# A change to a kernel

A Trainium2 kernel in raw Bass. Each change is traced through the code before it is run; then its result is given, and at the end why.

## The inputs

From the reference program:

~~~python
D_MODEL = 1024
BATCH = 1
SEQ = 512
DEPTH = 2
N_A_LAYERS = DEPTH // 2
N_B_LAYERS = DEPTH - N_A_LAYERS
CONV_WIDTH = 31
D_FF = 2816
FFN_CONV_WIDTH = 3
N_HEADS = 8
HEAD_DIM = 64
V_DIM = 2 * HEAD_DIM
Q_BLOCK = 128
EPS = 1e-6
NEG_INF = -1e30
kernel_name = "yoco_conformer_diffattn_convffn"
_drawn_inputs = setup_inputs
def setup_inputs(seed: int = 0) -> dict:
    key = jax.random.key(seed)
    ks = iter(jax.random.split(key, 40))
    def nrm(shape, scale):
        return jax.random.normal(next(ks), shape, jnp.float32) * scale
    def gain(shape):
        return 1.0 + 0.05 * jax.random.normal(next(ks), shape, jnp.float32)
    na, nbl, d = N_A_LAYERS, N_B_LAYERS, D_MODEL
    qk_width = N_HEADS * 2 * HEAD_DIM
    v_width = N_HEADS * V_DIM
    return {
        "x": nrm((BATCH, SEQ, d), 1.0),
        "conv_norm_g": gain((na, d)),
        "conv_pw1_w": nrm((na, d, 2 * d), d ** -0.5),
        "conv_pw1_b": nrm((na, 2 * d), 0.02),
        "conv_dw_w": nrm((na, CONV_WIDTH, d), CONV_WIDTH ** -0.5),
        "conv_dw_b": nrm((na, d), 0.02),
        "conv_ln_g": gain((na, d)),
        "conv_ln_b": nrm((na, d), 0.02),
        "conv_pw2_w": nrm((na, d, d), d ** -0.5),
        "conv_pw2_b": nrm((na, d), 0.02),
        "kv_norm_g": gain((d,)),
        "w_k": nrm((d, qk_width), d ** -0.5),
        "w_v": nrm((d, v_width), d ** -0.5),
        "k_norm_g": gain((HEAD_DIM,)),
        "attn_norm_g": gain((nbl, d)),
        "w_q": nrm((nbl, d, qk_width), d ** -0.5),
        "q_norm_g": gain((nbl, HEAD_DIM)),
        "lambda_q1": nrm((nbl, HEAD_DIM), 0.1),
        "lambda_k1": nrm((nbl, HEAD_DIM), 0.1),
        "lambda_q2": nrm((nbl, HEAD_DIM), 0.1),
        "lambda_k2": nrm((nbl, HEAD_DIM), 0.1),
        "subln_g": gain((nbl, V_DIM)),
        "w_o": nrm((nbl, v_width, d), v_width ** -0.5),
        "ffn_norm_g": gain((DEPTH, d)),
        "ffn_w_in": nrm((DEPTH, d, 2 * D_FF), d ** -0.5),
        "ffn_dw_w": nrm((DEPTH, FFN_CONV_WIDTH, 2 * D_FF), FFN_CONV_WIDTH ** -0.5),
        "ffn_dw_b": nrm((DEPTH, 2 * D_FF), 0.02),
        "ffn_w_out": nrm((DEPTH, D_FF, d), D_FF ** -0.5),
    }
def setup_inputs(seed=0):
    import zlib
    import numpy as np
    out = dict(_drawn_inputs(seed))
    spreads = {}
    factors = {'conv_ln_b': 2.674,
     'k_norm_g': 3.409,
     'attn_norm_g': 3.393,
     'q_norm_g': 2.799,
     'lambda_k1': 4.885,
     'lambda_q2': 5.458,
     'lambda_k2': 8.0,
     'ffn_dw_b': 2.812}
    for name, (base, spread) in spreads.items():
        noise = np.random.default_rng([zlib.crc32(name.encode()), seed]).standard_normal(out[name].shape)
        drawn = base * np.exp(spread * noise) if base else spread * noise
        out[name] = __import__('jax').numpy.asarray(drawn.astype(out[name].dtype))
    for name, factor in factors.items():
        out[name] = (out[name] * factor).astype(out[name].dtype)
    return out
~~~

## The kernel

This version passes the check below. Parts that the changes do not touch are left out, as marked.

~~~python
import math
from contextlib import ExitStack, contextmanager
import numpy as np
import concourse.bass as bass
from concourse import mybir
F32 = mybir.dt.float32
F32R = mybir.dt.float32r
BF16 = mybir.dt.bfloat16
ALU = mybir.AluOpType
ACT = mybir.ActivationFunctionType
AX_X = mybir.AxisListType.X
P = 128
D = 1024
SEQ = 512
KT = D // P
TB = SEQ // P
TAPS = 31
D_FF = 2816
FT = D_FF // P
FTAPS = 3
HEADS = 8
HD = 64
VD = 2 * HD
EPS = 1e-6
NEG = -1e30
LAM_INIT = 0.8 - 0.6 * math.exp(-0.3)
RING = 2
SLOT = KT * 2 * P
TILE0 = 2
# ... lines 30 to 32 left out
PE_TILES = [4, 5, 6, 7]
# ... lines 34 to 37 left out
BAND = (TAPS + 2) * HD
# ... lines 39 to 46 left out
PARAM_AT = {}
N_PARAMS = 0
for _name, _width in PARAM_WIDTHS:
    PARAM_AT[_name] = N_PARAMS
    N_PARAMS += _width
def unit_plan():
    first, widths = {}, []
    def phase(name, count, width=SLOT):
        first[name] = len(widths)
        widths.extend([width] * count)
    def ffn(layer):
        for c, tiles in enumerate(CHUNKS):
# ... lines 59 to 68 left out
FIRST, WIDTHS, STARTS = unit_plan()
UNITS = len(WIDTHS)
SETS = [[3], [2, 0], [1]]
# ... lines 72 to 76 left out
def component(h, n, c):
    return 8 * h + 2 * PLACE[SETS[n][0]] + (c + 1) * len(SETS[n])
SLOTS = [["turn K"], [], ["turn C"], ["turn Q"], ["output"], ["score A"], ["norm output"], ["score B"],
# ... lines 80 to 89 stand in the diff
        dense(*(divmod(i, 24) if i < 24 * GROUPS else (GROUPS, i - 24 * GROUPS)))
        if i >= LEAD:
# ... lines 92 to 102 left out
        self.engine, self.semaphore, self.base, self.count = engine, semaphore, 0, 0
    def mark(self, instruction):
        instruction.then_inc(self.semaphore, 1)
        self.count += 1
        return self.count
    def wait(self, count):
        self.engine.wait_ge(self.semaphore, self.base + count)
    @contextmanager
    def loop(self, times, each):
        before = self.base + self.count
# ... lines 113 to 116 left out
        self.base, self.count = before + each * times, 0
def trunk(nc, x_t, stream, params, lambdas, out_t):
    with ExitStack() as ctx:
        def sb(name, shape, dtype=F32):
            return ctx.enter_context(nc.sbuf_tensor(name, shape, dtype))
        def sem(name):
            return ctx.enter_context(nc.semaphore(name))
        HOME = 2048
        top = -(-nc.sbuf_base // HOME) * HOME
        def put(name, at, shape, dtype=F32):
            size = 2 if dtype == BF16 else 4
            end = at + -(-math.prod(shape[1:]) * size // 64) * 64
            return nc.alloc_sbuf_tensor_at(name, shape, dtype, offset=at)[(slice(None),) * len(shape)], end
        x, at = put("x", top, [P, KT, SEQ])
        xg_hi, at = put("xg_hi", at, [P, KT, SEQ], F32R)
        xg_lo, at = put("xg_lo", at, [P, KT, SEQ], F32R)
# ... lines 133 to 144 stand in the diff
        act_lo, area = put("act_lo", at, [P, KT, SEQ], F32R)
        eps = small[:, 0:1]
        gq8 = small[:, 1:2]
        gsub = small[:, 2:3]
        neg_lam = small[:, 3:4]
        lam_sum = small[:, 4:6]
        lam_exp = small[:, 6:8]
        rs_t = small[:, 8:12]
# ... lines 153 to 167 stand in the diff
        ms, own_area = put("ms", at, [P, SEQ])
        UP = SEQ + FTAPS - 1
        ffn_u, at = put("ffn_u", own_area, [P, 4, UP])
        ffn_t, at = put("ffn_t", at, [P, 4, SEQ])
        CP = SEQ + TAPS - 1
        conv_u, at = put("conv_u", conv_area, [P, KT, CP])
        u2, at = put("u2", at, [P, BANDS, PHASE_COLS])
        assert at <= area
        conv_a, at = put("conv_a", own_area, [P, 2, SEQ])
        conv_b, at = put("conv_b", at, [P, SEQ])
        conv_c, at = put("conv_c", at, [P, KT, SEQ])
        ln_sq, at = put("ln_sq", at, [P, 2, SEQ])
        band_sb, at = put("band_sb", at, [P, 2 * SLOT])
        zeros = band_sb[:, 2 * SLOT - BAND:2 * SLOT]
        neg_mean = conv_a[:, 0, :]
        lam_in, at = put("lam_in", at, [P, 4, HD])
        lam_prod, at = put("lam_prod", at, [P, 2, HD])
        v_hi, at = put("v_hi", area, [P, 2, TB, 2 * VD], F32R)
        v_lo, at = put("v_lo", at, [P, 2, TB, 2 * VD], F32R)
        k_sb, at = put("k_sb", at, [P, 2, TB, 2 * P])
        q_sb, at = put("q_sb", at, [P, 2, TB, 2 * P])
        kq_sq, at = put("kq_sq", at, [P, TB, 2 * P])
        kT_hi, at = put("kT_hi", at, [P, SEQ], F32R)
        kT_lo, at = put("kT_lo", at, [P, SEQ], F32R)
        qT_hi, at = put("qT_hi", at, [P, SEQ], F32R)
        qT_lo, at = put("qT_lo", at, [P, SEQ], F32R)
        dT_hi, at = put("dT_hi", at, [P, 10 * P], F32R)
        dT_lo, at = put("dT_lo", at, [P, 10 * P], F32R)
        prob, at = put("prob", at, [P, 2, 2, SEQ])
        o_sb, at = put("o_sb", at, [P, TB, VD])
        bank = [ctx.enter_context(nc.psum_tensor(f"bank{n}", [P, SEQ], F32)) for n in range(8)]
        CONV = (4, 5, 6)
        BIAS = 3
# ... lines 201 to 206 stand in the diff
        x_in = [sem(f"x_in{n}") for n in range(KT)]
        w_in = [sem(f"w_in{n}") for n in range(RING)]
# ... lines 209 to 211 left out
        w_hi_done = sem("w_hi_done")
        w_hi_part = sem("w_hi_part")
        w_lo_done = sem("w_lo_done")
        tiles = sem("tiles")
        banks_free = sem("banks_free")
# ... lines 217 to 222 left out
        x_new = sem("x_new")
        xg_hi_done = sem("xg_hi_done")
        xg_lo_done = sem("xg_lo_done")
        sq_done = sem("sq_done")
        sq_added = sem("sq_added")
        norm_mm = sem("norm_mm")
        norm_ms = sem("norm_ms")
        norm_rs = sem("norm_rs")
# ... lines 231 to 240 left out
        pad_done = sem("pad_done")
# ... lines 242 to 248 stand in the diff
        band_out = sem("band_out")
# ... lines 250 to 256 left out
        var_ms = sem("var_ms")
# ... lines 258 to 267 stand in the diff
        turned_lo = sem("turned_lo")
        s_done = sem("s_done")
        m_done = sem("m_done")
        e_done = sem("e_done")
# ... lines 272 to 277 left out
        o_root = sem("o_root")
        o_normed = sem("o_normed")
# ... lines 280 to 285 stand in the diff
            return par[:, bass.ds(at, width)]
        gains = {"conv": ("conv_norm_g", 0), "ffn0": ("ffn_norm_g", 0), "kqv": None, "ffn1": ("ffn_norm_g", KT)}
        row_gain = {FIRST["kqv"] + 3 * g + u: ("kv_norm_g", "attn_norm_g", "kv_norm_g")[u]
                    for g in range(GROUPS) for u in range(3)}
        XG = {"conv": 0, "ffn0": KT, "kqv": 2 * KT, "ffn1": 3 * KT}
        SQ = XG
# ... lines 292 to 299 left out
        def _(sp):
            sp.dma_start(par[:, 0:FIRST_PARAMS], params[:, 0:FIRST_PARAMS]).then_inc(par_in, 16)
            sp.dma_start(w_raw[:, 0, 0:SLOT // 2], stream[:, 0:SLOT // 2]).then_inc(w_first, 16)
            for k in range(KT):
                sp.dma_start(x[:, k, :], x_t[k * P:(k + 1) * P, :]).then_inc(x_in[k], 16)
                if k == 1:
                    sp.dma_start(w_raw[:, 0, SLOT // 2:SLOT], stream[:, SLOT // 2:SLOT]).then_inc(w_in[0], 16)
            sp.dma_start(w_raw[:, 1, :], stream[:, STARTS[1]:STARTS[2]]).then_inc(w_in[1], 16)
# ... lines 308 to 333 stand in the diff
                load_band(n)
            load_band(2)
            load_band(3)
            for n in range(4, BANDS):
                if n in (4, 5):
                    sp.wait_ge(band_used, n - 3)
                    sp.dma_start(w_raw[:, n % 2, :], stream[:, STARTS[KT + n % 2]:STARTS[KT + n % 2 + 1]]).then_inc(w_in[n % 2], 16)
                sp.wait_ge(band_used, n - 1)
                load_band(n)
            n = KT + RING
# ... lines 344 to 351 stand in the diff
                        sp.wait_ge(w_lo_done, n + j - RING + 1 + RING * i)
                        sp.dma_start(w_raw[:, j, 0:width],
                                     stream[:, bass.ds(STARTS[n] + j * width + RING * width * i, width)]
                                     ).then_inc(w_in[j], 16)
# ... lines 356 to 361 left out
        def _(pool):
# ... lines 363 to 376 left out
            def sum_squares(stage):
                at = SQ[stage]
                for k in range(KT):
                    pool.wait_ge(sq_done, at + k + 1)
                    if k == 0:
                        pool.tensor_copy(sq_sum, sq[:, k % 2, :]).then_inc(sq_added, 1)
                    else:
                        pool.wait_ge(sq_added, 2 + at + k)
                        pool.tensor_tensor(sq_sum, sq_sum, sq[:, k % 2, :], ALU.add).then_inc(sq_added, 1)
            def power(out, in_, shape):
                return pool.tensor_tensor(out, in_, half.broadcast_to(shape), ALU.pow)
            sum_squares("ffn0")
            sum_squares("kqv")
            def dense(g, q):
# ... lines 391 to 421 stand in the diff
            def split_weights(n, j):
                act.wait_ge(w_in[j], (n - j) * (16 // RING) + 16)
                act.wait_ge(tiles, TILE0 + 2 * n - 2)
                act.activation(w_hi[:, j, :], w_raw[:, j, :], ACT.Copy).then_inc(w_hi_done, 1)
# ... lines 426 to 505 left out
            for k in range(KT):
                act.wait_ge(y_n, k + 1)
                act.activation(conv_c[:, k, :], conv_c[:, k, :], ACT.Silu, bias=p("ln_b", k),
                               scale=p("ln_g", k)).then_inc(y_s, 1)
                act.wait_ge(y_s, k + 1)
                act.activation(act_hi[:, k, :], conv_c[:, k, :], ACT.Copy).then_inc(a_hi_done, 1)
            def residual_units(first, count, stage, ahead=1):
                for u in range(count):
                    n = first + u
# ... lines 515 to 527 stand in the diff
            residual_units(FIRST["pw2"], KT // 2, "ffn0")
            def ffn(layer, next_stage):
                for c, count in enumerate(CHUNKS):
                    n0 = FIRST["in", layer, c]
# ... lines 532 to 536 left out
                    def unit(i, j):
                        n, f, t = n0 + j + 2 * i, f0 + j + 2 * i, t0 + j + 2 * i
                        for s in range(2):
                            act.wait_ge(u_done, 2 * f + s + 1)
                            act.wait_ge(a_lo_done, KT + f + 1)
                            at = layer * 2 * FT + s * FT
                            act.activation(ffn_t[:, 2 * j + s, :], ffn_u[:, 2 * j + s, FTAPS - 1:UP], ACT.Identity,
                                           bias=p("ffn_dw_b", at + t),
                                           scale=p("ffn_dw_w", (at + t) * FTAPS + FTAPS - 1)).then_inc(tap0, 1)
                        act.wait_ge(taps_done, 2 * f + 1)
                        act.activation(ffn_t[:, 2 * j, :], ffn_t[:, 2 * j, :], ACT.Silu).then_inc(silu_done, 1)
                        split_weights(n + 2, j)
                        act.wait_ge(prod_done, f + 1)
                        act.activation(act_hi[:, bass.ds(t - t0, 1), :], ffn_t[:, 2 * j + 1, :].rearrange("p (a b) -> p a b", a=1),
                                       ACT.Copy).then_inc(a_hi_done, 1)
# ... lines 552 to 558 left out
            def dense(g, q):
# ... lines 560 to 565 stand in the diff
                    if q % 8 == 0:
                        act.sem_inc(w_hi_done, 3 * GROUPS)
# ... lines 568 to 573 left out
                u, part = divmod(q, 4)
# ... lines 575 to 580 stand in the diff
                        got = act.activation(v_hi[:, g % 2, b, :], bank[2 * (n % RING) + part // 2][:, (b % 2) * 2 * P:(b % 2 + 1) * 2 * P],
                                             ACT.Copy, scale=rs_t[:, b:b + 1])
# ... lines 583 to 597 left out
            def step(h, name):
# ... lines 599 to 601 left out
                elif name == "turn Q":
                    act.wait_ge(turned, 2 * h + 2)
                    act.activation(qT_hi[:, :], bank[6][:, :], ACT.Copy, scale=gq8).then_inc(turned_hi, 1)
                elif name == "output":
# ... lines 606 to 612 stand in the diff
                    act.activation(act_hi[:, h, :], bank[7][:, :], ACT.Copy, scale=gsub).then_inc(oT_h, 1)
                elif name.startswith("score"):
# ... lines 615 to 621 left out
        def _(dve):
            own = Own(dve, dve_own)
            sub = ALU.subtract
            def split_weights(n, j):
                dve.wait_ge(w_hi_done, n + 1)
                dve.tensor_tensor(w_lo[:, j, :], w_raw[:, j, :], w_hi[:, j, :].bitcast(F32), sub).then_inc(w_lo_done, 1)
# ... lines 628 to 636 left out
            def xg_lo_tile(stage, k):
                scale = p(gains[stage][0], gains[stage][1] + k) if gains[stage] else 1.0
                dve.wait_ge(xg_hi_done, XG[stage] + k + 1)
                dve.scalar_tensor_tensor(out=xg_lo[:, k, :], in0=x[:, k, :], scalar=scale,
                                         in1=xg_hi[:, k, :].bitcast(F32), op0=ALU.mult, op1=sub).then_inc(xg_lo_done, 1)
# ... lines 642 to 756 left out
            for k in range(KT + 1):
                if k < KT:
                    dve.tensor_tensor(conv_c[:, k, :], conv_c[:, k, :], rs, ALU.mult).then_inc(y_n, 1)
                if k >= 1:
                    dve.wait_ge(a_hi_done, k)
                    dve.tensor_tensor(act_lo[:, k - 1, :], conv_c[:, k - 1, :], act_hi[:, k - 1, :].bitcast(F32),
                                      sub).then_inc(a_lo_done, 1)
            def residual_units(first, stage, bias=None):
                for u in range(KT // 2):
# ... lines 766 to 777 stand in the diff
                            new = dve.scalar_tensor_tensor(out=x[:, k, :], in0=b, scalar=p(bias, k), in1=x[:, k, :],
                                                           op0=ALU.add, op1=ALU.add)
                        if stage is not None:
# ... lines 781 to 797 stand in the diff
                split_weights(FIRST["in", layer, 0] + 1, 1)
                inverse_root(2 if layer == 0 else 4)
                for c, count in enumerate(CHUNKS):
                    n0 = FIRST["in", layer, c]
                    f0 = layer * FT + sum(CHUNKS[:c])
                    t0 = sum(CHUNKS[:c])
                    def unit(i, j, split=True):
                        n, f, t = n0 + j + 2 * i, f0 + j + 2 * i, t0 + j + 2 * i
                        for s in range(2):
                            dve.wait_ge(tiles, TILE0 + 2 * n + s + 1)
                            u = ffn_u[:, 2 * j + s, :]
                            v = ffn_t[:, 2 * j + s, :]
                            w = (layer * 2 * FT + s * FT + t) * FTAPS
                            dve.tensor_tensor(u[:, FTAPS - 1:UP], bank[2 * j + s][:, :], rs, ALU.mult).then_inc(u_done, 1)
                            if s == 0 and split:
                                split_weights(n + 1, 1 - j)
                            dve.wait_ge(u_done, 2 * f + s + 1)
                            if s == 1:
                                dve.sem_inc(banks_free, 1)
                            dve.wait_ge(tap0, 2 * f + s + 1)
                            own.wait(own.mark(dve.scalar_tensor_tensor(
                                out=v, in0=u[:, 1:1 + SEQ], scalar=p("ffn_dw_w", w + 1), in1=v,
                                op0=ALU.mult, op1=ALU.add)))
                            dve.scalar_tensor_tensor(out=v, in0=u[:, 0:SEQ], scalar=p("ffn_dw_w", w), in1=v,
                                                     op0=ALU.mult, op1=ALU.add).then_inc(taps_done, 1)
                        dve.wait_ge(taps_done, 2 * f + 2)
                        dve.wait_ge(silu_done, f + 1)
                        dve.tensor_tensor(v, v, ffn_t[:, 2 * j, :], ALU.mult).then_inc(prod_done, 1)
                        dve.wait_ge(a_hi_done, KT + f + 1)
                        dve.tensor_tensor(act_lo[:, bass.ds(t - t0, 1), :], v.rearrange("p (a b) -> p a b", a=1),
                                          act_hi[:, bass.ds(t - t0, 1), :].bitcast(F32), sub).then_inc(a_lo_done, 1)
                    first = 0
                    if c == 0:
                        unit(0, 0, split=False)
                        unit(0, 1)
                        first = 1
# ... lines 834 to 836 left out
                    residual_units(FIRST["out", layer, c], next_stage if c == 2 else None)
# ... lines 838 to 845 stand in the diff
                    if q % 8 == 4:
# ... lines 847 to 852 stand in the diff
                u, part = divmod(q, 4)
                if part % 2 == 1:
                    if g == 0 and q == 1:
                        dve.wait_ge(norm_ms, 3)
                        dve.reciprocal(rs_t, rs_t_in).then_inc(norm_rs, 1)
# ... lines 858 to 881 stand in the diff
                dve.wait_ge(dT_h, 3 * h + n + 1)
# ... lines 883 to 894 left out
            def differ(h, n):
                if (h, n) == (0, 0):
                    dve.wait_ge(lam_exped, 1)
# ... lines 898 to 910 stand in the diff
                    dve.wait_ge(turned_hi, 2 * h + 1)
                    dve.scalar_tensor_tensor(out=kT_lo[:, :], in0=bank[7][:, :], scalar=p("k_norm_g"),
                                             in1=kT_hi[:, :].bitcast(F32), op0=ALU.mult, op1=sub).then_inc(turned_lo, 1)
                elif name == "turn Q":
                    dve.wait_ge(turned_hi, 2 * h + 2)
                    dve.scalar_tensor_tensor(out=qT_lo[:, :], in0=bank[6][:, :], scalar=gq8,
# ... lines 917 to 926 stand in the diff
                                             in1=act_hi[:, h, :].bitcast(F32), op0=ALU.mult, op1=sub).then_inc(oT_l, 1)
# ... lines 928 to 939 left out
                    d_lo(h, 1)
# ... lines 941 to 961 stand in the diff
                    begin(n)
                early = count - late
                order = [(m, k) for m in range(2) for k in range(early)]
                if late <= 2:
                    order += [(m, k) for m in range(2) for k in range(early, count)]
                else:
                    order += [(m, k) for k in range(early, count) for m in range(2)]
# ... lines 969 to 982 stand in the diff
            pe.wait_ge(const_ready, 4)
            pe.sem_inc(tiles, TILE0)
# ... lines 985 to 1032 left out
            def ffn(layer):
                hi, lo = xg_hi, xg_lo
                for c, count in enumerate(CHUNKS):
# ... lines 1036 to 1042 stand in the diff
                        for j in range(2):
                            unit(n0 + 2 * i + j, j, hi, lo, KT)
                    a0 = 2 + KT + layer * FT + sum(CHUNKS[:c])
                    residual_units(FIRST["out", layer, c], act_hi, act_lo, count, 2, lambda k: pe.wait_ge(a_lo_done, a0 + k + 1))
# ... lines 1047 to 1057 stand in the diff
                j = n % RING
# ... lines 1059 to 1143 left out
                    turn(h, 2)
# ... lines 1145 to 1156 stand in the diff
def unit_block(w, rows, columns):
# ... lines 1158 to 1160 left out
def stream_of(i):
    blocks = []
    pairs = [(2 * u, 2 * u + 1) for u in range(KT // 2)]
    def ffn(layer):
        done = 0
        for tiles in CHUNKS:
# ... lines 1167 to 1172 left out
    blocks.extend(unit_block(w, (0, KT), c) for c in pairs for w in (i["w_k"], i["w_q"][0], i["w_v"]))
# ... lines 1174 to 1181 left out
    params = np.concatenate([
        column_tiles(i["conv_norm_g"]), column_tiles(i["conv_pw1_b"]),
        i["conv_dw_w"][0].reshape(TAPS, KT, P).transpose(2, 1, 0).reshape(P, KT * TAPS),
        column_tiles(i["conv_dw_b"]), column_tiles(i["conv_ln_g"]), column_tiles(i["conv_ln_b"]),
        column_tiles(i["conv_pw2_b"]), column_tiles(i["kv_norm_g"]), column_tiles(i["attn_norm_g"]),
        column_tiles(i["ffn_norm_g"]),
# ... lines 1188 to 1201 left out
    got = _run(nc, [arrays], core_ids=[0]).results[0]["out_t"]
    return np.ascontiguousarray(got.T).reshape(1, SEQ, D)
~~~

## The check

Each version is built for the chip and then run in the instruction-level simulator with its race detector on. The run must end, and the outputs must be finite and agree with the reference within bounds. A version can fail by a data race, a semaphore race, a deadlock, NaN or inf, wrong values, a read of memory that it has not written, or a refusal by the build. The simulator fills memory that was never written with NaN and refuses most reads of bytes that still belong to an earlier tile.

## Change 1, to the kernel above

~~~diff
--- before.py
+++ after.py
@@ -80,10 +80,15 @@
          [], ["turn A", "turn output"], ["score C"], ["turn B"]]
 LATE = ("turn C", "output", "norm output", "turn output")
 LEAD = 20
-EARLY = [divmod(n, 5) for n in range(20)] + [(0, 5), (1, 5)]
-FILL = {q: EARLY[len(EARLY) * q // LEAD:len(EARLY) * (q + 1) // LEAD] for q in range(LEAD)}
-FILL.update({LEAD: [(0, 6)], LEAD + 1: [(1, 6)]})
-FILLED = [piece for pieces in FILL.values() for piece in pieces]
+WO_PAIRS = [2, 3, 0, 1]
+PART = 5
+HELD = 6
+FILL = {q: [("part",) + divmod(n, PART) for n in (2 * q, 2 * q + 1)] for q in range(10)}
+for n in range(4 * HELD):
+    FILL.setdefault(10 + 10 * n // (4 * HELD), []).append(("held",) + divmod(n, HELD))
+FILL.update({LEAD + 1: [("held", 0, 6), ("held", 1, 6)], LEAD + 2: [("held", 2, 6), ("held", 3, 6)],
+             LEAD + 3: [("last", m, k) for m in range(3) for k in (PART, PART + 1)]})
+PART_ADDED = {3: 0, 5: 1, 8: 2, 10: 3}
 LETTER = {"A": 0, "B": 1, "C": 2}
 def attention_schedule(dense, step):
     for i in range(LEAD + 24 * GROUPS):
@@ -133,12 +138,14 @@
         w_raw, at = put("w_raw", at, [P, RING, SLOT])
         w_hi, at = put("w_hi", at, [P, RING, SLOT], F32R)
         w_lo, at = put("w_lo", at, [P, RING, SLOT], F32R)
+        wo_hi = xg_hi.rearrange("p (j k) s -> p j (k s)", j=2)
+        wo_lo = xg_lo.rearrange("p (j k) s -> p j (k s)", j=2)
         par, at = put("par", at, [P, N_PARAMS])
         ident, at = put("ident", at, [P, P])
         ones, at = put("ones", at, [P, P])
         ident16, at = put("ident16", at, [P, P], BF16)
         mask16, at = put("mask16", at, [P, P], BF16)
-        small, at = put("small", at, [P, 112])
+        small, at = put("small", at, [P, 128])
         conv_area = -(-at // HOME) * HOME
         at = conv_area
         act_hi, at = put("act_hi", at, [P, KT, SEQ], F32R)
@@ -153,15 +160,16 @@
         rs_t_in = small[:, 12:16]
         neg_max = small[:, 16:24]
         prob_sum = small[:, 24:32]
-        inv = small[:, 32:40]
+        inv = small[:, 108:124].rearrange("p (h b c) -> p h b c", h=2, c=2)
+        ratio = small[:, 32:36]
         o_ms = small[:, 44:48]
         o_in = small[:, 48:52]
-        o_rs = small[:, 52:56]
+        o_scale = small[:, 52:56]
         half = small[:, 56:57]
         dw_b_sum = small[:, 57:58]
         dw_b_mean = small[:, 58:59]
         stat = small[:, 60:76]
-        stat_in = small[:, 76:92]
+        kq_scale = small[:, 76:92]
         sq, at = put("sq", area, [P, 2, SEQ])
         sq_sum, at = put("sq_sum", at, [P, SEQ])
         rs, at = put("rs", at, [P, SEQ])
@@ -201,6 +209,7 @@
         VAR = 0
         band = nc.dram_tensor("band", (len(PE_TILES), P, BAND), F32, kind="Internal").ap()
         NORM = 7
+        WO_LAST = (4, 5, 6, 2)
         par_in = sem("par_in")
         par_rest = sem("par_rest")
         lam_in_sem = sem("lam_in")
@@ -242,7 +251,7 @@
         c_tap = sem("c_tap")
         c_done = sem("c_done")
         zeros_set = sem("zeros_set")
-        band_zero = sem("band_zero")
+        band_zero = [sem(f"band_zero{n}") for n in range(2)]
         band_set = sem("band_set")
         band_in = [sem(f"band_in{n}") for n in range(4)]
         band_used = sem("band_used")
@@ -258,10 +267,11 @@
         var_rs = sem("var_rs")
         y_n = sem("y_n")
         y_s = sem("y_s")
-        kqv_half = sem("kqv_half")
+        v_half = sem("v_half")
         v_hi_s = sem("v_hi_s")
         kq_squared = sem("kq_squared")
         kq_summed = sem("kq_summed")
+        kq_rooted = sem("kq_rooted")
         kq_normed = sem("kq_normed")
         turned = sem("turned")
         turned_hi = sem("turned_hi")
@@ -280,6 +290,8 @@
         oT_done = sem("oT_done")
         oT_h = sem("oT_h")
         oT_l = sem("oT_l")
+        part_done = sem("part_done")
+        part_added = sem("part_added")
         out_s = sem("out_s")
         def p(name, n=0, width=1):
             at = PARAM_AT[name] + n
@@ -308,26 +320,31 @@
             sp.dma_start(par[:, FIRST_PARAMS:N_PARAMS], params[:, FIRST_PARAMS:N_PARAMS]).then_inc(par_rest, 16)
             sp.dma_start(lam_in, lambdas).then_inc(lam_in_sem, 16)
             def fill(tile):
-                sp.dma_start(bass.AP(band.tensor, tile * P * BAND, [[BAND, P], [1, BAND]]), zeros).then_inc(band_zero, 16)
+                sp.dma_start(bass.AP(band.tensor, tile * P * BAND, [[BAND, P], [1, BAND]]), zeros).then_inc(band_zero[tile // 2], 16)
             def load_band(n):
                 tile, h = divmod(n, 2)
                 for r in range(PHASES):
                     sp.dma_start(band_home(n)[r * HD:(r + 1) * HD, :],
                                  bass.AP(band.tensor, (tile * P + h * HD) * BAND + r * HD, [[BAND, HD], [1, SLOT]])
                                  ).then_inc(band_in[band_slot(n)], 16)
+            def scatter(pair):
+                sp.wait_ge(band_zero[pair], 32)
+                for i in (2 * pair, 2 * pair + 1):
+                    for h in range(2):
+                        sp.dma_start(bass.AP(band.tensor, (i * P + h * HD) * BAND + HD, [[BAND + 1, HD], [HD, TAPS]]),
+                                     bass.AP(params.tensor, h * HD * N_PARAMS + PARAM_AT["dw_w"] + PE_TILES[i] * TAPS,
+                                             [[N_PARAMS, HD], [1, TAPS]]),
+                                     allow_slow_non_contiguous=True).then_inc(band_set, 16)
             sp.wait_ge(zeros_set, 1)
             for n in range(RING, KT, RING):
                 for j in range(RING):
                     sp.wait_ge(w_lo_done, n + j - RING + 1)
                     sp.dma_start(w_raw[:, j, :], stream[:, STARTS[n + j]:STARTS[n + j + 1]]).then_inc(w_in[j], 16)
-                for tile in {RING: (0, 1), 2 * RING: (2, 3)}.get(n, ()):
-                    fill(tile)
-            sp.wait_ge(band_zero, 16 * len(PE_TILES))
-            for i, m in enumerate(PE_TILES):
-                for h in range(2):
-                    sp.dma_start(bass.AP(band.tensor, (i * P + h * HD) * BAND + HD, [[BAND + 1, HD], [HD, TAPS]]),
-                                 bass.AP(params.tensor, h * HD * N_PARAMS + PARAM_AT["dw_w"] + m * TAPS, [[N_PARAMS, HD], [1, TAPS]]),
-                                 allow_slow_non_contiguous=True).then_inc(band_set, 16)
+                if n == RING:
+                    for tile in range(len(PE_TILES)):
+                        fill(tile)
+                else:
+                    scatter((n - 2 * RING) // RING)
             sp.wait_ge(band_set, 32 * len(PE_TILES))
             for n in range(2):
                 sp.wait_ge(w_lo_done, KT - RING + n + 1)
@@ -344,8 +361,15 @@
             while n < UNITS:
                 width = WIDTHS[n]
                 count = 1
-                while n + count < UNITS and WIDTHS[n + count] == width:
+                while n + count < UNITS and WIDTHS[n + count] == width and n + count != FIRST["wo"]:
                     count += 1
+                if n == FIRST["wo"]:
+                    for u, pair in enumerate(WO_PAIRS):
+                        sp.wait_ge(w_lo_done, n + u - RING + 1)
+                        sp.dma_start(w_raw[:, u % RING, :], stream[:, STARTS[n + pair]:STARTS[n + pair + 1]]
+                                     ).then_inc(w_in[u % RING], 16)
+                    n += len(WO_PAIRS)
+                    continue
                 assert n % RING == 0 and count % RING == 0
                 with sp.Fori(0, count // RING) as i:
                     for j in range(RING):
@@ -391,31 +415,24 @@
                 if g == GROUPS or q % 2 == 0:
                     return
                 q //= 2
-                u, part = divmod(q, 4)
-                if u < 2 and part % 2 == 1:
-                    kq = (k_sb, q_sb)[u][:, g % 2, part - 1:part + 1, :]
-                    pool.wait_ge(kqv_half, 6 * g + 2 * u + part // 2 + 1)
-                    if (g, u) > (0, 0):
-                        pool.wait_ge(kq_summed, 2 * g + u)
-                    pool.tensor_tensor(kq_sq[:, part - 1:part + 1, :], kq, kq, ALU.mult).then_inc(kq_squared, 1)
-                if q in (6, 9):
+                if q in (5, 8):
                     u = q // 8
                     pool.wait_ge(kq_summed, 2 * g + u + 1)
-                    own.wait(own.mark(pool.tensor_scalar(stat_in, stat, 1.0 / HD, EPS, ALU.mult, ALU.add)))
-                    own.wait(own.mark(power(stat_in, stat_in, [P, 4 * TB])))
-                    kq = (k_sb, q_sb)[u][:, g % 2, :, :].rearrange("p b (c d) -> p (b c) d", c=4)
-                    pool.tensor_tensor(kq, kq, stat_in.rearrange("p (a b) -> p a b", b=1).broadcast_to([P, 4 * TB, HD]),
-                                       ALU.mult).then_inc(kq_normed, 1)
+                    own.wait(own.mark(pool.tensor_scalar(kq_scale, stat, 1.0 / HD, EPS, ALU.mult, ALU.add)))
+                    own.wait(own.mark(power(kq_scale, kq_scale, [P, 4 * TB])))
+                    by_block = kq_scale.rearrange("p (b c) -> p b c", c=4)
+                    pool.tensor_tensor(by_block, by_block, rs_t.rearrange("p (b c) -> p b c", c=1).broadcast_to([P, TB, 4]),
+                                       ALU.mult).then_inc(kq_rooted, 1)
             def step(h, name):
                 if name == "output":
                     pool.wait_ge(o_squared, h + 1)
                     own.wait(own.mark(pool.tensor_scalar(o_in, o_ms, 1.0 / VD, EPS, ALU.mult, ALU.add)))
-                    power(o_rs, o_in, [P, TB]).then_inc(o_root, 1)
+                    own.wait(own.mark(power(o_in, o_in, [P, TB])))
+                    pool.tensor_tensor(o_scale, o_in, inv[:, h % 2, :, 0], ALU.mult).then_inc(o_root, 1)
             attention_schedule(dense, step)
-            sum_squares("ffn1")
         @block.scalar
         def _(act):
-            places = iter(range(96, 112))
+            places = iter(range(92, 108))
             def fetch_table(function):
                 at = next(places)
                 act.activation(small[:, at:at + 1], eps, function)
@@ -515,13 +532,13 @@
                     split = n + ahead
                     if split in row_gain:
                         pass
-                    elif split < UNITS and n != FIRST["pw2"] and n != FIRST["wo"] + 1:
-                        if n == FIRST["wo"]:
-                            split = n + 2
+                    elif split < UNITS and n not in (FIRST["pw2"], FIRST["wo"], FIRST["wo"] + 1, FIRST["wo"] + 2):
                         split_weights(split, split % RING)
                     if stage is not None:
                         for k in (2 * u, 2 * u + 1):
                             act.wait_ge(x_new, SQ[stage] - KT + k + 1)
+                            if n == FIRST["wo"]:
+                                act.wait_ge(tiles, TILE0 + 2 * n + 2)
                             xg_tile(stage, k)
                     if split == FIRST["kqv"]:
                         split_gained(split, range(4))
@@ -560,6 +577,16 @@
                 if g == GROUPS:
                     if q == 0:
                         split_weights(FIRST["wo"] + 1, 1)
+                    if q in (3, 4, 8, 9):
+                        j, half = divmod((3, 4, 8, 9).index(q), 2)
+                        n = FIRST["wo"] + RING + j
+                        cols = slice(half * SLOT // 2, (half + 1) * SLOT // 2)
+                        if half == 0:
+                            act.wait_ge(w_in[j], (n - j) * (16 // RING) + 16)
+                            act.wait_ge(tiles, TILE0 + 2 * FIRST["wo"])
+                        got = act.activation(wo_hi[:, j, cols], w_raw[:, j, cols], ACT.Copy)
+                        if half == 1:
+                            got.then_inc(w_hi_done, 1)
                     return
                 n = FIRST["kqv"] + 3 * g + q // 8
                 if n + 1 == FIRST["wo"]:
@@ -575,6 +602,16 @@
                 if g == 0 and q == 1:
                     act.wait_ge(norm_mm, 3)
                     act.activation(rs_t_in, bank[NORM][:, 0:TB], ACT.Sqrt, bias=eps, scale=1.0 / D).then_inc(norm_ms, 1)
+                if u < 2 and part % 2 == 1:
+                    act.wait_ge(tiles, TILE0 + 2 * n + part // 2 + 1)
+                    if (g, u, part) == (0, 0, 1):
+                        act.wait_ge(norm_rs, 3)
+                    if (g, u) > (0, 0):
+                        act.wait_ge(kq_summed, 2 * g + u)
+                    for b in (part - 1, part):
+                        got = act.activation(kq_sq[:, b, :], bank[2 * (n % RING) + part // 2][:, (b % 2) * 2 * P:(b % 2 + 1) * 2 * P],
+                                             ACT.Square, scale=rs_t[:, b:b + 1])
+                    got.then_inc(kq_squared, 1)
                 if u == 2 and part % 2 == 1:
                     act.wait_ge(tiles, TILE0 + 2 * n + part // 2 + 1)
                     for b in (part - 1, part):
@@ -606,7 +643,7 @@
                     act.wait_ge(o_done, h + 1)
                     for b in range(TB):
                         got = act.activation(o_sb[:, b, :], bank[7][:, b * VD:(b + 1) * VD], ACT.Square,
-                                             accum_out=o_ms[:, b:b + 1])
+                                             scale=inv[:, h % 2, b, 0:1], accum_out=o_ms[:, b:b + 1])
                     got.then_inc(o_squared, 1)
                 elif name == "turn output":
                     act.wait_ge(oT_done, h + 1)
@@ -766,12 +803,14 @@
                     n = first + u
                     if n + 1 in row_gain:
                         split_gained(n + 1, range(4))
-                    elif n + 1 < UNITS and n not in (FIRST["wo"], FIRST["wo"] + 1, FIRST["pw2"]):
+                    elif n + 1 < UNITS and n not in (FIRST["wo"], FIRST["wo"] + 1, FIRST["wo"] + 2, FIRST["pw2"]):
                         split_weights(n + 1, (n + 1) % RING)
                     for j in range(2):
                         k = 2 * u + j
                         dve.wait_ge(tiles, TILE0 + 2 * n + j + 1)
                         b = bank[2 * (n % RING) + j][:, :]
+                        if n in (FIRST["wo"] + 2, FIRST["wo"] + 3):
+                            b = bank[WO_LAST[2 * (n - FIRST["wo"] - 2) + j]][:, :]
                         if bias is None:
                             new = dve.tensor_tensor(x[:, k, :], b, x[:, k, :], ALU.add)
                         else:
@@ -781,17 +820,13 @@
                             new.then_inc(x_new, 1)
                         else:
                             own.mark(new)
-                        if stage not in (None, "out") and n != FIRST["wo"]:
+                        if stage not in (None, "out"):
                             xg_lo_tile(stage, k)
                     if stage is not None:
                         dve.wait_ge(x_new, (4 * KT if stage == "out" else SQ[stage]) - KT + k + 1)
                     else:
                         own.wait(own.count)
                     dve.sem_inc(banks_free, 1)
-                    if n == FIRST["wo"]:
-                        split_weights(n + 2, (n + 2) % RING)
-                        for k in range(2):
-                            xg_lo_tile(stage, k)
             residual_units(FIRST["pw2"], "ffn0", "pw2_b")
             def ffn(layer, next_stage):
                 own.wait(own.mark(dve.memset(ffn_u[:, :, 0:FTAPS - 1], 0.0)))
@@ -838,8 +873,19 @@
             ffn(0, "kqv")
             def dense(g, q):
                 if g == GROUPS:
-                    if q == 3:
+                    if q == 2:
                         split_weights(FIRST["wo"] + 1, 1)
+                    if q in PART_ADDED:
+                        tile = PART_ADDED[q]
+                        dve.wait_ge(part_done, tile + 1)
+                        dve.tensor_tensor(x[:, 4 + tile, :], bank[tile][:, :], x[:, 4 + tile, :], ALU.add).then_inc(part_added, 1)
+                    if q in (6, 7, 11, 12):
+                        j, half = divmod((6, 7, 11, 12).index(q), 2)
+                        cols = slice(half * SLOT // 2, (half + 1) * SLOT // 2)
+                        dve.wait_ge(w_hi_done, FIRST["wo"] + RING + j + 1)
+                        got = dve.tensor_tensor(wo_lo[:, j, cols], w_raw[:, j, cols], wo_hi[:, j, cols].bitcast(F32), sub)
+                        if half == 1:
+                            got.then_inc(w_lo_done, 1)
                     return
                 n = FIRST["kqv"] + 3 * g + q // 8
                 if n + 1 == FIRST["wo"]:
@@ -847,6 +893,18 @@
                         split_weights(n + 1, (n + 1) % RING)
                 elif 2 <= q % 8 < 6:
                     split_gained(n + 1, [q % 8 - 2])
+                if q in (14, 19):
+                    u = q // 16
+                    j = (FIRST["kqv"] + 3 * g + u) % RING
+                    dve.wait_ge(kq_rooted, 2 * g + u + 1)
+                    for half in range(2):
+                        to = (k_sb, q_sb)[u][:, g % 2, 2 * half:2 * half + 2, :].rearrange("p b (c d) -> p (b c) d", c=4)
+                        by = kq_scale[:, 2 * TB * half:2 * TB * (half + 1)].rearrange("p (a d) -> p a d", d=1)
+                        got = dve.tensor_tensor(to, bank[2 * j + half][:, :].rearrange("p (a d) -> p a d", d=HD),
+                                                by.broadcast_to([P, 2 * TB, HD]), ALU.mult)
+                    got.then_inc(kq_normed, 1)
+                    dve.wait_ge(kq_normed, 2 * g + u + 1)
+                    dve.sem_inc(banks_free, 1)
                 if q % 2 == 0:
                     return
                 q //= 2
@@ -858,24 +916,19 @@
                         dve.wait_ge(norm_rs, 3)
                     if u == 2:
                         dve.wait_ge(v_hi_s, 2 * g + part // 2 + 1)
-                    else:
-                        dve.wait_ge(tiles, TILE0 + 2 * n + part // 2 + 1)
-                    for b in (part - 1, part):
-                        of = bank[2 * (n % RING) + part // 2][:, (b % 2) * 2 * P:(b % 2 + 1) * 2 * P]
-                        if u == 2:
+                        for b in (part - 1, part):
+                            of = bank[2 * (n % RING) + part // 2][:, (b % 2) * 2 * P:(b % 2 + 1) * 2 * P]
                             got = dve.scalar_tensor_tensor(out=v_lo[:, g % 2, b, :], in0=of, scalar=rs_t[:, b:b + 1],
                                                            in1=v_hi[:, g % 2, b, :].bitcast(F32), op0=ALU.mult, op1=sub)
-                        else:
-                            got = dve.tensor_scalar((k_sb, q_sb)[u][:, g % 2, b, :], of, rs_t[:, b:b + 1], None, ALU.mult)
-                    got.then_inc(kqv_half, 1)
-                    if part == 3:
-                        dve.wait_ge(kqv_half, 6 * g + 2 * u + 2)
-                        dve.sem_inc(banks_free, 1)
+                        got.then_inc(v_half, 1)
+                        if part == 3:
+                            dve.wait_ge(v_half, 2 * g + 2)
+                            dve.sem_inc(banks_free, 1)
                 if q in (5, 8):
                     u = q // 8
                     dve.wait_ge(kq_squared, 4 * g + 2 * u + 2)
                     if (g, u) > (0, 0):
-                        dve.wait_ge(kq_normed, 2 * g + u)
+                        dve.wait_ge(kq_rooted, 2 * g + u)
                     dve.tensor_reduce(stat, kq_sq[:, :, :].rearrange("p b (c d) -> p (b c) d", c=4), AX_X,
                                       ALU.add).then_inc(kq_summed, 1)
             def d_lo(h, n):
@@ -898,13 +951,16 @@
                     own.wait(own.mark(dve.tensor_tensor(neg_lam, lam_exp[:, 1:2], lam_exp[:, 0:1], sub)))
                     own.wait(own.mark(dve.tensor_scalar(neg_lam, neg_lam, LAM_INIT, None, sub)))
                 dve.wait_ge(e_done, component(h, n, 1))
+                lo, hi = min(SETS[n]), max(SETS[n]) + 1
+                rows = slice(lo, hi, hi - 1 - lo if hi - lo > 1 else 1)
+                total = prob_sum.rearrange("p (b c) -> p b c", c=2)
+                own.wait(own.mark(dve.reciprocal(inv[:, h % 2, rows, :], total[:, rows, :])))
+                own.wait(own.mark(dve.scalar_tensor_tensor(out=ratio[:, rows], in0=inv[:, h % 2, rows, 1], scalar=neg_lam,
+                                                           in1=total[:, rows, 0], op0=ALU.mult, op1=ALU.mult)))
                 for b in SETS[n]:
                     w = slice(COLUMN[b], COLUMN[b] + (b + 1) * P)
-                    own.wait(own.mark(dve.reciprocal(inv[:, 2 * b:2 * b + 2], prob_sum[:, 2 * b:2 * b + 2])))
-                    own.wait(own.mark(dve.tensor_scalar(prob[:, n % 2, 1, w], prob[:, n % 2, 1, w],
-                                                        inv[:, 2 * b + 1:2 * b + 2], neg_lam, ALU.mult, ALU.mult)))
-                    dve.scalar_tensor_tensor(out=prob[:, n % 2, 0, w], in0=prob[:, n % 2, 0, w],
-                                             scalar=inv[:, 2 * b:2 * b + 1], in1=prob[:, n % 2, 1, w],
+                    dve.scalar_tensor_tensor(out=prob[:, n % 2, 0, w], in0=prob[:, n % 2, 1, w],
+                                             scalar=ratio[:, b:b + 1], in1=prob[:, n % 2, 0, w],
                                              op0=ALU.mult, op1=ALU.add).then_inc(d_done, 1)
             def step(h, name):
                 if name == "turn K":
@@ -917,10 +973,9 @@
                                              in1=qT_hi[:, :].bitcast(F32), op0=ALU.mult, op1=sub).then_inc(turned_lo, 1)
                 elif name == "norm output":
                     dve.wait_ge(o_root, h + 1)
-                    for b in range(TB):
-                        got = dve.tensor_scalar(o_sb[:, b, :], bank[7][:, b * VD:(b + 1) * VD], o_rs[:, b:b + 1],
-                                                None, ALU.mult)
-                    got.then_inc(o_normed, 1)
+                    dve.tensor_tensor(o_sb[:, :, :], bank[7][:, :].rearrange("p (b d) -> p b d", d=VD),
+                                      o_scale.rearrange("p (b d) -> p b d", d=1).broadcast_to([P, TB, VD]),
+                                      ALU.mult).then_inc(o_normed, 1)
                 elif name == "turn output":
                     dve.wait_ge(oT_h, h + 1)
                     dve.scalar_tensor_tensor(out=act_lo[:, h, :], in0=bank[7][:, :], scalar=gsub,
@@ -941,21 +996,22 @@
                 elif name == "turn C":
                     d_lo(h, 2)
             attention_schedule(dense, step)
+            dve.wait_ge(part_added, 4)
             residual_units(FIRST["wo"], "ffn1")
             ffn(1, "out")
         @block.tensor
         def _(pe):
             def weights(w, j, k, m):
                 return w[:, j, (k * 2 + m) * P:(k * 2 + m + 1) * P]
-            def passes(out, j, m, k, hi, lo, count):
-                for s, (w, v) in enumerate(((w_hi, hi), (w_hi, lo), (w_lo, hi))):
-                    got = pe.matmul(out, weights(w, j, k, m), v[:, k, :], start=(k == 0 and s == 0),
-                                    stop=(k == count - 1 and s == 2), skip_group_check=True)
+            def passes(out, j, m, k, hi, lo, first, last, whi=w_hi, wlo=w_lo):
+                for s, (w, v) in enumerate(((whi, hi), (whi, lo), (wlo, hi))):
+                    got = pe.matmul(out, weights(w, j, k, m), v[:, k, :], start=(k == first and s == 0),
+                                    stop=(k == last and s == 2), skip_group_check=True)
                 return got
             def begin(n):
                 pe.wait_ge(w_lo_done, n + 1)
                 pe.wait_ge(banks_free, n + 1)
-            def unit(n, j, hi, lo, count, late=0, ready=None, between=None, at=None, begun=False):
+            def unit(n, j, hi, lo, count, late=0, ready=None, between=None, at=None, begun=False, each=None):
                 if begun:
                     pe.wait_ge(w_first_lo, 1)
                 else:
@@ -969,14 +1025,20 @@
                 for m, k in order:
                     if ready and m == 0:
                         ready(k)
-                    got = passes(bank[2 * j + m][:, :], j, m, k, hi, lo, count)
+                    got = passes(bank[2 * j + m][:, :], j, m, k, hi, lo, 0, count - 1)
                     if k == count - 1:
                         got.then_inc(tiles, 1)
                     if between and (m, k) == (0, at):
                         between()
+                    if each and m == 0:
+                        each(k)
             def square_sum(stage_n):
                 pe.wait_ge(sq_added, 2 + KT * (stage_n + 1))
                 pe.matmul(bank[NORM][:, :], ones[:, :], sq_sum, start=True, stop=True).then_inc(norm_mm, 1)
+            def square_add(k):
+                pe.wait_ge(sq_done, SQ["ffn1"] + k + 1)
+                pe.matmul(bank[NORM][:, :], ones[:, :], sq[:, k % 2, :], start=(k == 0), stop=(k == KT - 1),
+                          skip_group_check=True).then_inc(norm_mm if k == KT - 1 else sq_added, 1)
             def xg_ready(stage):
                 return lambda k: pe.wait_ge(xg_lo_done, XG[stage] + k + 1)
             pe.wait_ge(dve_const, 1)
@@ -1036,7 +1098,10 @@
                     n0 = FIRST["in", layer, c]
                     i0 = 0
                     if c == 0:
-                        unit(n0, 0, hi, lo, KT, 2, xg_ready(f"ffn{layer}"), lambda: square_sum(1 if layer == 0 else 3), KT - 3)
+                        if layer == 0:
+                            unit(n0, 0, hi, lo, KT, 2, xg_ready("ffn0"), lambda: square_sum(1), KT - 3)
+                        else:
+                            unit(n0, 0, hi, lo, KT, 2, xg_ready("ffn1"), each=lambda k: k > 2 and square_add(k))
                         unit(n0 + 1, 1, hi, lo, KT)
                         i0 = 1
                     with pe.Fori(i0, count // 2) as i:
@@ -1047,11 +1112,23 @@
             ffn(0)
             def dense(g, q):
                 if g == GROUPS:
-                    for tile, k in FILL.get(q, []):
-                        if k == 0 and tile % 2 == 0:
-                            begin(FIRST["wo"] + tile // 2)
+                    for kind, tile, k in FILL.get(q, []):
                         pe.wait_ge(oT_l, k + 1)
-                        passes(bank[tile][:, :], tile // 2, tile % 2, k, act_hi, act_lo, KT)
+                        if kind == "part":
+                            if k == 0 and tile % 2 == 0:
+                                begin(FIRST["wo"] + tile // 2)
+                            got = passes(bank[tile][:, :], tile // 2, tile % 2, k, act_hi, act_lo, 0, PART - 1)
+                            if k == PART - 1:
+                                got.then_inc(part_done, 1)
+                        elif kind == "held":
+                            if k == 0:
+                                pe.wait_ge(part_added, tile + 1)
+                                pe.wait_ge(w_lo_done, FIRST["wo"] + RING + tile // 2 + 1)
+                            passes(bank[tile][:, :], tile // 2, tile % 2, k, act_hi, act_lo, 0, KT - 1, wo_hi, wo_lo)
+                        else:
+                            if (tile, k) == (0, PART):
+                                pe.wait_ge(e_done, 8 * HEADS)
+                            passes(bank[WO_LAST[tile]][:, :], tile // 2, tile % 2, k, act_hi, act_lo, PART, KT - 1)
                     return
                 u, b = divmod(q // 2, 4)
                 n = FIRST["kqv"] + 3 * g + u
@@ -1145,12 +1222,17 @@
             attention_schedule(dense, step)
             pe.wait_ge(oT_l, HEADS)
             for tile in range(4):
-                for k in range(KT):
-                    if (tile, k) not in FILLED:
-                        got = passes(bank[tile][:, :], tile // 2, tile % 2, k, act_hi, act_lo, KT)
-                got.then_inc(tiles, 1)
-            unit(FIRST["wo"] + 2, 0, act_hi, act_lo, KT)
-            unit(FIRST["wo"] + 3, 1, act_hi, act_lo, KT)
+                passes(bank[tile][:, :], tile // 2, tile % 2, KT - 1, act_hi, act_lo, 0, KT - 1, wo_hi, wo_lo).then_inc(tiles, 1)
+            for m in range(3):
+                if m == 2:
+                    square_add(0)
+                    square_add(1)
+                passes(bank[WO_LAST[m]][:, :], m // 2, m % 2, KT - 1, act_hi, act_lo, PART, KT - 1).then_inc(tiles, 1)
+            pe.wait_ge(x_new, SQ["ffn1"] - KT + 3)
+            for k in range(PART, KT):
+                got = passes(bank[WO_LAST[3]][:, :], 1, 1, k, act_hi, act_lo, PART, KT - 1)
+            got.then_inc(tiles, 1)
+            square_add(2)
             ffn(1)
 def column_tiles(v):
     return v.reshape(-1, P).T
~~~

### Trace

**Step 1. Hunks.**
- Schedule tables: FILL pieces become "part", "held" and "last"; PART_ADDED is added.
- Views wo_hi and wo_lo over xg_hi and xg_lo; `small` grows from 112 to 128 columns; inv, ratio, o_scale and kq_scale are placed.
- WO_LAST = (4, 5, 6, 2); semaphores v_half, kq_rooted, part_done, part_added and a band_zero pair.
- SP: band zeros and scatter are interleaved with loads; wo units load in pair order 2, 3, 0, 1.
- Pool: k/q squaring and normalising go, roots stay; `sum_squares("ffn1")` goes.
- ACT: wo splits at q 3, 4, 8, 9; k/q squares from PSUM; a scaled output square; split conditions.
- DVE: part adds, wo_lo, k/q normalising from PSUM, the ratio form of differ, wider norm output, residual banks.
- PE: passes with first/last, square_add, new FILL handling, new tail, `each` in ffn(1).

**Step 2. Columns of `small`.** ratio is 32:36, kq_scale 76:92, places 92..107, and inv 108:124 (2·4·2 = 16). These are disjoint within 128.

**Step 3. Band.** n = 2 issues four fills; n = 4 calls scatter(0) and n = 6 calls scatter(1). Each waits for `band_zero[pair], 32`, which is exactly its two fills. The total band_set of 128 is unchanged.

**Step 4. k and q.** ACT squares wait on tiles per half and increment kq_squared four times per group, matching `4 * g + 2 * u + 2`. Is kq_sq overwritten early? ACT waits `kq_summed, 2 * g + u`. Is kq_scale overwritten while DVE reads it? DVE normalises u = 0 at q 14 and waits kq_normed there; it sums u = 1 only at q 17, and Pool's next write follows that sum. stat is guarded by kq_rooted. Index: bank half has a = 8 groups of 64, and kq_scale supplies 8·half onward, which agrees. ACT and DVE never meet on a bank, since kq_rooted follows kq_squared. PE's u = 2 at q 16 needs the release at q 14, an earlier slot. The first squares need rs_t: `act.wait_ge(norm_rs, 3)` comes after ACT's own norm_ms. No defect here.

**Step 5. differ.** New d = prob0 + prob1·(inv1·neg_lam·sum0), which is sum0 times the old value. ACT's square takes scale inv0 and o_scale = root·inv0, so the algebra agrees. Rows for SETS[1] = [2, 0]: slice(0, 3, 2), rows 0 and 2. inv is double-buffered by h % 2, and DVE's norm output for h waits o_root, which follows Pool's read, before head h+2.

**Step 6. wo data flow.** Units WO and WO+1 hold pairs 2 and 3 and feed part tiles in banks 0..3, k 0..4, on q 0..9. Tile 0 ends at q 2, tile 1 at q 4, tile 2 at q 7, tile 3 at q 9; DVE adds at 3, 5, 8, 10. Held tile 0 starts at q 10 and waits part_added 1 and w_lo_done WO+3 (DVE q 7). Held tile 2 starts at q 15 and needs WO+4 (DVE q 12). Is wo_hi written over live xg? `act.wait_ge(tiles, TILE0 + 2 * FIRST["wo"])` puts it after every kqv matmul. SLOT is 2048, and half of xg_hi is 4·512 = 2048. The SP wait for slot 1 of WO+3 is w_lo_done WO+2, satisfied at DVE q 2. These counts agree.

**Step 7. Tail banks.** Banks 4, 5, 6 wait `e_done, 8 * HEADS`; bank 2 waits for three new x tiles, so DVE has read it. tiles rises to +4 for the held tiles, +7 after three "last" tiles, +8 at the end; DVE's residual waits are +1..+8 in that order. ACT's overwrite of wo_hi's j = 0 half by xg tiles waits tiles +2, and k = 4 waits x_new 5, after tiles 2 and 3 are done. The middle lines of the schedule's tail are left out; LEAD+1..LEAD+3 appear to be its last slots.

**Step 8. Squares for ffn1.** The removed Pool loop released each sq slot independently of PE's progress. PE now does it: square_add(0) and (1) before the m = 2 pass, (2) after the last wo tile, and 3..7 inside `unit(n0, 0, hi, lo, KT, 2, ...)`'s replacement, through `each=lambda k: k > 2 and square_add(k)`. Buffer: `sq` is [P, 2, SEQ], read as `sq[:, k % 2, :]`. So the square of tile 5 needs slot 1, which still holds tile 3 until square_add(3).

First trips: x tiles 0 and 1 give sq 0 and 1; PE adds them. Tiles 2 and 3 refill both slots. square_add(2) frees slot 0 for tile 4. All of that proceeds.

Tile 5: can square_add(3) run by then? It lies behind `begin(n)` for n0 = WO+4, whose first line is `pe.wait_ge(w_lo_done, n + 1)`, that is WO+5. That count comes from splitting unit WO+4.

**Step 9. Who splits WO+4.** In ACT's residual_units the split is skipped for WO, WO+1 and WO+2, and taken at n = WO+3, the u = 3 trip. ACT reaches it only after the u = 2 trip's `for k in (2 * u, 2 * u + 1)`, which runs xg_tile for 4 and 5. DVE likewise splits WO+4 only at u = 3, after `xg_lo_tile(stage, k)` for 5, and it needs ACT's w_hi_done WO+5.

Could something else raise w_lo_done to WO+5? The increments are one per unit: WO, WO+1, then WO+2 and WO+3 at half 1. That stops at WO+4.

So the chain is: square of tile 5 needs add 3; add 3 needs begin(WO+4); begin needs the split of WO+4; the split stands behind ACT's tile 5.

**Step 10. What is hidden.** The body of ACT's xg_tile is left out. No printed Pool, DVE or PE line writes sq, and square_add(0) is reached while ACT is in this loop, so the square most plausibly lies in xg_tile, with a wait on sq_added for the slot. If xg_tile writes xg_hi first, DVE gets past tile 5, yet ACT still stops at the square before the split. If it had no such wait, tile 5's square would overwrite tile 3's slot unread, a race; the old Pool loop on the same two slots also needed such a wait.

**Step 11. Does the old order matter?** Before, Pool added tile 3 as soon as sq_done rose, needing nothing from PE, so ACT could go on to the split. The change has tied that release to PE's next unit.

**Step 12. Weighing.** Attention, wo splitting and bank reuse close on their printed waits. The ring of two squares against begin(WO+4) forms a cycle of ACT, DVE and PE that holds on every schedule, provided the square is made in xg_tile. The forecast is a hang at the start of the second FFN; a race on sq comes second, if the hidden wait is missing.

Verdict before the run: it deadlocks (chance of passing: 14 in 100).

### Result

The version deadlocked.

~~~text
DeadlockException: Deadlock detected!
simulate(): machine quiescent with 11 timeline(s) still parked — deadlock:
  Core 0: PE waits for DVE, DVE waits for ACT, ACT waits for PE.
  The program has branches, so an instruction said to be still to come may never run.
  Core 0: PE is stuck at I-8766 (EventSemaphore, just before kernel.py:1008): w_lo_done (Sem118) is 62 and must be >= 63. DVE I-4141 (TensorTensor, kernel.py:664) would add 1, but DVE is stuck at it; 19 more instructions would add to it.
  Core 0: DVE is stuck at I-4141 (TensorTensor, kernel.py:664): w_hi_done (Sem116) is 62 and must be >= 63. ACT I-1725 (Activation, kernel.py:442) would add 1, but comes 2 instructions after I-1722, where ACT is stuck; 17 more instructions would add to it.
  Core 0: ACT is stuck at I-1722 (Activation, kernel.py:458): sq_added (Sem131) is 29 and must be >= 30. PE I-8783 (Matmult, kernel.py:1040) would add 1, but comes 13 instructions after I-8766, where PE is stuck; 3 more instructions would add 
~~~

## Trying a fix

Steps 8 and 9 found this cycle. The messages fit them: PE waits for `w_lo_done` 63 in `begin`, DVE for `w_hi_done` 63, and ACT, at 29 of 30 on `sq_added`, for `square_add(3)`. DVE is already past `xg_lo_tile` 5, so ACT's split must precede its u = 2 tiles.

~~~diff
--- before.py
+++ after.py
@@ -533,5 +533,7 @@
                     if split in row_gain:
                         pass
-                    elif split < UNITS and n not in (FIRST["pw2"], FIRST["wo"], FIRST["wo"] + 1, FIRST["wo"] + 2):
+                    elif split < UNITS and n not in (FIRST["pw2"], FIRST["wo"], FIRST["wo"] + 1, FIRST["wo"] + 3):
+                        if n == FIRST["wo"] + 2:
+                            split = n + 2
                         split_weights(split, split % RING)
                     if stage is not None:
~~~

The earlier split waits for `tiles` at `TILE0 + 2 * FIRST["wo"] + 6`. PE reaches that before `square_add(0)`, after its last reads of `w_hi` slot 0, so no new cycle or overwrite appears. DVE then splits at u = 3, and `banks_free` already counts the u = 2 trip, so PE reaches `square_add(3)`. Adds 4 and 5 release squares 6 and 7. The main risk is a race or wrong value in the second FFN that the deadlock hid. Chance of passing: 79 in 100.

The patched version passed the check.

The pass confirms that taking WO+4's split ahead of ACT's u = 2 tiles breaks the ring, a cure; it was not run on a chip. The order is slightly more than needed: tile 4's work now comes behind WO+4's split too. "must precede its u = 2 tiles" is too strong: preceding tile 5's square suffices, and add 3 ahead of `begin` would also do. The forecast's slot releases rest on the left-out `xg_tile`.

## Why change 1 failed

The rule that decides the case, from the code and the message: a slot's release may not stand behind a wait that can be met only after the slot's next write. Before the change, Pool's `sum_squares("ffn1")` freed the slots without PE. A chip would hang too (not run): the Trainium skill's page on debugging hangs names unsatisfiable semaphore waits as a cause.

The trace in hindsight. The forecast was right, and steps 8 and 9, which decided it, hold.

Step 10 rested on the left-out body of ACT's tile routine. The message settles that ACT waits there on sq_added, so the conditional race of a missing wait does not arise. DVE's place in the message also shows the case that step 10 put as xg_hi written first.

Step 8 took `begin` as the start of `unit`; the message bears that out. Step 7's remark on the schedule's last slots was also a guess, but the patched version ran with it.

To carry over. When the consumer of a two-slot ring moves to another engine, list which releases come before that engine's next blocking wait, and check that what the wait needs does not stand behind the producer's next slot.
